# A change to a kernel

A Trainium2 kernel in Tile. Each change is traced through the code before it is run; then its result is given, and at the end why.

## The inputs

From the reference program:

~~~python
D_MODEL = 1024
BATCH = 1
SEQ = 512
DEPTH = 1
SSD_INNER = 2 * D_MODEL
SSD_HEAD_DIM = 64
SSD_HEADS = SSD_INNER // SSD_HEAD_DIM
SSD_GROUPS = 8
SSD_HEADS_PER_GROUP = SSD_HEADS // SSD_GROUPS
SSD_STATE = 128
SSD_CONV = 4
SSD_CHUNK = 128
SSD_CONV_DIM = SSD_INNER + 2 * SSD_GROUPS * SSD_STATE
SC_WIDTH = D_MODEL
SC_KERNEL = 3
N_EXPERTS = 64
TOP_K = 8
N_EXPERT_GROUPS = 8
TOPK_EXPERT_GROUPS = 4
D_EXPERT = 256
ROUTED_SCALE = 2.5
MOE_BLOCK = 128
LN_EPS = 1e-5
RMS_EPS = 1e-5
ALPHA = (2.0 * DEPTH) ** 0.25
BETA = (8.0 * DEPTH) ** -0.25
_IN_SIZES = (SSD_INNER, SSD_CONV_DIM, SSD_HEADS, SC_WIDTH, SC_WIDTH, SC_WIDTH, D_MODEL, D_MODEL)
IN_COLS = int(sum(_IN_SIZES))
IN_SPLITS = [int(v) for v in np.cumsum(_IN_SIZES)[:-1]]
kernel_name = "hybrid_ssd_shortconv_moe_block"
~~~

The reference program's inputs, by name, type and shape:

~~~text
x: float32 [1, 512, 1024]
c: float32 [1, 1024]
w_ada: float32 [1, 1024, 6144]
b_ada: float32 [1, 6144]
w_in: float32 [1, 1024, 11296]
ssd_conv_w: float32 [1, 4, 4096]
ssd_conv_b: float32 [1, 4096]
ssd_dt_bias: float32 [1, 32]
ssd_A_log: float32 [1, 32]
ssd_D: float32 [1, 32]
ssd_norm_w: float32 [1, 2048]
w_ssd_out: float32 [1, 2048, 1024]
sc_conv_w: float32 [1, 3, 1024]
w_sc_out: float32 [1, 1024, 1024]
w_o: float32 [1, 1024, 1024]
ln1_g: float32 [1, 1024]
ln1_b: float32 [1, 1024]
router_w: float32 [1, 1024, 64]
router_bias: float32 [1, 64]
w_gate: float32 [1, 64, 1024, 256]
w_up: float32 [1, 64, 1024, 256]
w_down: float32 [1, 64, 256, 1024]
sh_gate: float32 [1, 1024, 256]
sh_up: float32 [1, 1024, 256]
sh_down: float32 [1, 256, 1024]
ln2_g: float32 [1, 1024]
ln2_b: float32 [1, 1024]
~~~

## The kernel

This version passes the check below. Parts that the changes do not touch are left out, as marked.

~~~python
from contextlib import ExitStack
import concourse.bass as bass
import concourse.tile as tile
from concourse import mybir
from concourse._compat import with_exitstack
F32 = mybir.dt.float32
FR = mybir.dt.float32r
BF = mybir.dt.bfloat16
I32 = mybir.dt.int32
AF = mybir.ActivationFunctionType
OP = mybir.AluOpType
AX = mybir.AxisListType
PSUM = bass.MemoryType.PSUM
DRAM = bass.MemoryType.DRAM
T, D, P = 512, 1024, 128
KD = D // P
NT = T // P
NH, G, NS, HP = 32, 8, 128, 4
E, FE = 64, 256
ALPHA = 2.0 ** 0.25
EPS = 1e-5
NUNIT = 13
C_Z, C_X, C_B, C_C, C_DT = 0, 2048, 4096, 5120, 6144
C_SB, C_SC, C_SH, C_GA, C_GB = 6176, 7200, 8224, 9248, 10272
NCOL = 11296
@with_exitstack
def block_kernel(ctx: ExitStack, tc: tile.TileContext, a, out, dbg=None):
    nc = tc.nc
    dbg = dbg or {}
    V, S, PE, GP, SY = nc.vector, nc.scalar, nc.tensor, nc.gpsimd, nc.sync
    def dump(name, ap):
        if name in dbg:
            SY.dma_start(dbg[name], ap)
    const = ctx.enter_context(tc.tile_pool(name="const", bufs=1))
    up = ctx.enter_context(tc.tile_pool(name="units", bufs=NUNIT))
    dram = ctx.enter_context(tc.tile_pool(name="dram", bufs=1, space=DRAM))
    ps = ctx.enter_context(tc.tile_pool(name="ps", bufs=1, space=PSUM))
    def bank(tag, bufs, dt=F32):
        return ps.tile([P, 512], dt, name="ps_" + tag, tag=tag, bufs=bufs)
    def unit(shape, dt=F32):
        t_ = up.tile([P, 2048], dt, name="u", tag="u")
        if len(shape) == 1:
            return t_
        return t_.rearrange("p (a b) -> p a b", a=shape[0])
    def rw(x):
        return x.bitcast(F32)
    jp = const.tile([P, P], F32, name="jp")
    GP.iota(jp, pattern=[[1, P]], base=0, channel_multiplier=-1, allow_small_or_imprecise_dtypes=True)
    ident = const.tile([P, P], F32, name="ident")
    V.tensor_scalar(ident, jp, 0.0, None, op0=OP.is_equal)
    tri = const.tile([P, P], F32, name="tri")
    V.tensor_scalar(tri, jp, 0.0, None, op0=OP.is_ge)
    ones = const.tile([P, P], F32, name="ones")
    V.memset(ones, 1.0)
    ones_g = const.tile([P, P], F32, name="ones_g")
    V.memset(ones_g, 1.0 / 256.0)
    epsc = const.tile([P, 1], F32, name="epsc")
    V.memset(epsc, EPS)
    def transpose(o, i, n=P):
        return PE.transpose(o, i, ident[:n, :n])
    def matmul3(o, lh, ll, rh, rl, start, stop):
        PE.matmul(o, lh, rh, start=start, stop=False)
        PE.matmul(o, lh, rl, start=False, stop=False)
        PE.matmul(o, ll, rh, start=False, stop=stop)
    def rows_bcast(ap, n, parts=P):
        return bass.AP(tensor=ap.tensor, offset=ap.offset, ap=[[0, parts], [1, n]])
    cv = const.tile([P, P], F32, name="cv")
    SY.dma_start(cv[:8, :], a["c"].rearrange("o (k p) -> (o k) p", p=P))
    cps = bank("tr", 2)
    transpose(cps[:, :8], cv[:8, :], 8)
    cs = const.tile([P, KD], F32, name="cs")
    S.activation(cs, cps[:, :8], AF.Silu)
    x_sb = {}
    ada_cm = tc.tile_pool(name="adap", bufs=2)
    ada_p = ada_cm.__enter__()
    early = tc.tile_pool(name="early", bufs=1)
    ep = early.__enter__()
    for t in range(NT):
        if t % 2 == 0:
            xu = unit([2, D])
        x_sb[t] = xu[:, t % 2]
        SY.dma_start(x_sb[t], a["x"][0, t * P:(t + 1) * P, :])
    mod_d = dram.tile([12, 512], F32, name="mod_d")
    def ada(j0, pool, nm):
        acc = bank("pj", 3)
        for k in range(KD):
            w = unit([2048])
            SY.dma_start(w, a["w_ada"][0, k * P:(k + 1) * P, j0 * 512:(j0 + 4) * 512])
            for j in range(4):
                PE.matmul(acc[32 * j:32 * j + 1, :], cs[:, k:k + 1], w[:, j * 512:(j + 1) * 512],
                          start=(k == 0), stop=(k == KD - 1), tile_position=(0, 32 * j))
        res = pool.tile([P, 512], F32, name=nm, tag=nm)
        bada = pool.tile([P, 512], F32, name=nm, tag=nm)
        V.memset(res, 0.0)
        for j in range(4):
            SY.dma_start(bada[32 * j:32 * j + 1, :], a["b_ada"][:, (j0 + j) * 512:(j0 + j + 1) * 512])
            V.tensor_tensor(res[32 * j:32 * j + 1, :], acc[32 * j:32 * j + 1, :],
                            bada[32 * j:32 * j + 1, :], op=OP.add)
        return res
    def ada_rows(j0):
        res = ada(j0, wkp, "wk")
        for j in range(4):
            SY.dma_start(mod_d[j0 + j:j0 + j + 1, :], res[32 * j:32 * j + 1, :])
    m0 = ada(0, ada_p, "ada")
    mcol_ps = bank("tr", 2)
# ... lines 106 to 108 left out
    sh1 = const.tile([P, KD], F32, name="sh1")
    sc1 = const.tile([P, KD], F32, name="sc1")
# ... lines 111 to 113 left out
    def ln_stats(pool, src):
        st = pool.tile([P, 2, 6], F32, name="bst", bufs=2)
        for i in range(2):
            V.bn_stats(st[:, i, :], src[:, i * 512:(i + 1) * 512])
        mv = pool.tile([P, 2], F32, name="mv", bufs=2)
        V.bn_aggr(mv, st)
        rs = pool.tile([P, 1], F32, name="rs", bufs=2)
        S.activation(rs, mv[:, 1:2], AF.Sqrt, bias=epsc, scale=1.0)
        rstd = pool.tile([P, 1], F32, name="rstd", bufs=2)
        V.reciprocal(rstd, rs)
        return mv[:, 0:1], rstd
    hu = [(unit([4, T], FR), unit([4, T], FR)) for _ in range(2)]
    def hh(k):
        return hu[k // 4][0][:, k % 4, :]
    def hl(k):
        return hu[k // 4][1][:, k % 4, :]
    for t in range(NT):
        mu, rstd = ln_stats(ep, x_sb[t])
        V.tensor_scalar(x_sb[t], x_sb[t], mu, rstd, op0=OP.subtract, op1=OP.mult)
    wdt = ep.tile([P, KD, NH], F32, name="wdt")
    with nc.allow_non_contiguous_dma(reason="narrow columns"):
        SY.dma_start(wdt, a["w_in"][0, :, C_DT:C_DT + NH].rearrange("(k p) n -> p k n", p=P))
    dtp = bank("pj", 3)
    for k in range(KD):
        tp = bank("tr", 2)
        for t in range(NT):
            transpose(tp[:, t * P:(t + 1) * P], x_sb[t][:, k * P:(k + 1) * P])
        hr = ep.tile([P, T], F32, name="hr", bufs=4)
        V.tensor_scalar(hr, tp, sc1[:, k:k + 1], sh1[:, k:k + 1], op0=OP.mult, op1=OP.add)
        S.activation(hh(k), hr, AF.Copy)
        V.tensor_tensor(hl(k), hr, rw(hh(k)), op=OP.subtract)
# ... lines 145 to 147 left out
    dtb = ep.tile([P, NH], F32, name="dtb")
    SY.dma_start(dtb, rows_bcast(a["ssd_dt_bias"], NH))
    alog = ep.tile([P, NH], F32, name="alog")
    SY.dma_start(alog, rows_bcast(a["ssd_A_log"], NH))
    aneg = ep.tile([P, NH], F32, name="aneg")
    S.activation(aneg, alog, AF.Exp)
    V.tensor_scalar(aneg, aneg, -1.0, None, op0=OP.mult)
    dts = ep.tile([P, T], F32, name="dts")
# ... lines 156 to 159 left out
    dt = const.tile([P, NT, NH], F32, name="dt")
    V.tensor_reduce(dt, dtt.rearrange("p (t j h) -> p t h j", t=NT, j=4), axis=AX.X, op=OP.add)
    V.tensor_tensor(dt, dt, dtb[:, None, :].to_broadcast([P, NT, NH]), op=OP.add)
    u = ep.tile([P, NT, NH], F32, name="sp_u")
    S.activation(u, dt, AF.Abs)
    S.activation(u, u, AF.Exp, scale=-1.0)
    w1 = ep.tile([P, NT, NH], F32, name="sp_w")
    V.tensor_scalar(w1, u, 1.0, None, op0=OP.add)
    lw = ep.tile([P, NT, NH], F32, name="sp_l")
    S.activation(lw, w1, AF.Ln)
    er = ep.tile([P, NT, NH], F32, name="sp_e")
    V.tensor_scalar(er, w1, 1.0, None, op0=OP.subtract)
    V.tensor_tensor(er, u, er, op=OP.subtract)
    rc = ep.tile([P, NT, NH], F32, name="sp_r")
    V.reciprocal(rc, w1)
    V.tensor_tensor(er, er, rc, op=OP.mult)
    V.tensor_tensor(lw, lw, er, op=OP.add)
    V.scalar_tensor_tensor(dt, dt, 0.0, lw, op0=OP.max, op1=OP.add)
    dA = ep.tile([P, NT, NH], F32, name="dA")
# ... lines 179 to 182 left out
    acs = const.tile([P, NT, NH], F32, name="acs")
    V.tensor_copy(acs, cps2[:, :P].rearrange("p (t h) -> p t h", t=NT))
    cdec = const.tile([P, NT, NH], F32, name="cdec")
    S.activation(cdec, cps2[:, P:2 * P].rearrange("p (t h) -> p t h", t=NT), AF.Exp)
    sdec = const.tile([P, NT, NH], F32, name="sdec")
# ... lines 188 to 191 left out
    acT = ep.tile([P, P], F32, name="acT")
    V.tensor_copy(acT, atp[:, :P])
    acs_d = dram.tile([NT * NH, P], F32, name="acs_d")
# ... lines 195 to 197 left out
    vr = ep.tile([P, 2, P], F32, name="vr")
# ... lines 199 to 205 left out
    cw = const.tile([P, 4, 32], F32, name="cw")
    V.tensor_copy(cw, vps[:, :P].rearrange("p (k t) -> p k t", k=4))
    vec = const.tile([P, 72], F32, name="vec")
# ... lines 209 to 211 left out
    dall = ep.tile([P, NH], F32, name="dall")
    SY.dma_start(dall, rows_bcast(a["ssd_D"], NH))
    dcol = const.tile([P, 16], F32, name="dcol")
# ... lines 215 to 218 left out
    wsp = ctx.enter_context(tc.tile_pool(name="wsp", bufs=3))
    wkp = ctx.enter_context(tc.tile_pool(name="wk", bufs=6))
    work_cm = tc.tile_pool(name="work", bufs=1)
    work = work_cm.__enter__()
    def wk():
        return wkp.tile([P, T], F32, name="wk")
    def load_cols(w, c0, ncol):
        v = unit([2048])[:, :KD * ncol].rearrange("p (k n) -> p k n", k=KD)
        SY.dma_start(v, w[:, c0:c0 + ncol].rearrange("(k p) n -> p k n", p=P))
        return v
    def split(src):
        n = src.shape[1:]
        hi = wsp.tile([P, *n], FR, name="whi", tag="whi")
        lo = wsp.tile([P, *n], FR, name="wlo", tag="wlo")
        S.activation(hi, src, AF.Copy)
        V.tensor_tensor(lo, src, rw(hi), op=OP.subtract)
        return hi, lo
    def proj(src, o, xh, xl):
        hi, lo = split(src)
        for k in range(KD):
            matmul3(o, hi[:, k, :], lo[:, k, :], xh(k), xl(k), k == 0, k == KD - 1)
    class Cols:
        def __init__(self):
            self.r = {}
        def load(self, c0, n):
            v = load_cols(a["w_in"][0], c0, n * P)
            for i in range(n):
                self.r[c0 + i * P] = v[:, :, i * P:(i + 1) * P]
        def proj(self, c0, o):
            proj(self.r.pop(c0), o, hh, hl)
    win = Cols()
    yst, sst = {}, {}
    def ssd_load(g):
# ... lines 252 to 255 left out
        od = work.tile([P, 2, NT - 1, P], F32, name="od")
# ... lines 257 to 263 left out
    def ssd_proj(g):
        d = sst[g]
        for nm, c0, tl in (("x0", C_X + g * 256, 2 * g), ("x1", C_X + g * 256 + P, 2 * g + 1),
# ... lines 267 to 274 left out
            r = work.tile([P, T], F32, name="xbc", bufs=8)
# ... lines 276 to 278 left out
        for i in range(2):
            o = bank("pj", 3)
            win.proj(C_Z + g * 256 + i * P, o)
            r = work.tile([P, T], F32, name="zs", bufs=4)
# ... lines 283 to 285 left out
    def ssd_core(g):
# ... lines 287 to 292 left out
        def front(c):
            cs_ = slice(c * P, (c + 1) * P)
            last = c == NT - 1
            bc = work.tile([P, HP, P], F32, name="bc", bufs=2)
# ... lines 297 to 304 left out
            X = work.tile([P, HP, 64], F32, name="X", bufs=2)
            V.tensor_tensor(X, tp[:, 0:256].rearrange("p (h q) -> p h q", h=HP),
                            dt[:, c, hs, None].to_broadcast([P, HP, 64]), op=OP.mult)
            cbm = work.tile([P, P], F32, name="cbm", bufs=2)
            V.tensor_tensor(cbm, tp[:, 384:512], tri, op=OP.mult)
            Bt = Xd = None
            if not last:
                Bt = work.tile([P, P], F32, name="Bt", bufs=2)
                S.activation(Bt, tp[:, 256:384], AF.Copy)
                Xd = work.tile([P, HP, 64], F32, name="Xd", bufs=2)
                V.tensor_tensor(Xd, X, sdec[:, c, hs, None].to_broadcast([P, HP, 64]), op=OP.mult)
            e = work.tile([P, HP, P], F32, name="esc", bufs=2)
# ... lines 317 to 323 left out
        yt = work.tile([P, 2, NT, P], F32, name="yt", bufs=1)
        def back(c):
# ... lines 326 to 337 left out
            if c < NT - 1:
                PE.matmul(sp_[:, 0:256], Bt, Xd.rearrange("p h q -> p (h q)"), start=True, stop=True)
                Sn = work.tile([P, 256], F32, name="Sst", bufs=2)
# ... lines 341 to 363 left out
        for i in range(2):
            y = wk()
            V.scalar_tensor_tensor(y, x[i], dcol[:, 2 * g + i:2 * g + i + 1], yp[i], op0=OP.mult, op1=OP.add)
            V.tensor_tensor(y[:, P:], y[:, P:], yt[:, i, 1:].rearrange("p c l -> p (c l)"), op=OP.add)
            V.tensor_tensor(y, y, d["z%d" % i], op=OP.mult)
            sq = wk()
            S.activation(sq, y, AF.Square)
            PE.matmul(ssp, ones_g, sq, start=(i == 0), stop=(i == 1))
            gt.append(y)
        rr = wk()
        S.activation(rr, ssp, AF.Sqrt, bias=epsc, scale=1.0)
        V.reciprocal(rr, rr)
        for i in range(2):
            tl = 2 * g + i
            if tl % 4 == 0:
                d0 = (unit([4, T], FR), unit([4, T], FR))
                for q in range(4):
                    yst[tl + q] = (d0[0][:, q, :], d0[1][:, q, :])
            yh, yl = yst[tl]
            V.scalar_tensor_tensor(gt[i], gt[i], nw[:, tl:tl + 1], rr, op0=OP.mult, op1=OP.mult)
            S.activation(yh, gt[i], AF.Copy)
            V.tensor_tensor(yl, gt[i], rw(yh), op=OP.subtract)
        yield
    yau = [unit([4, T]) for _ in range(2)]
    def ya(j):
        return yau[j // 4][:, j % 4, :]
    def ya_part(qt):
        w = a["w_ssd_out"][0, qt * 512:(qt + 1) * 512]
        for j in range(KD):
            if j % 4 == 0:
                v = unit([4, 512])
                SY.dma_start(v, w[:, j * P:j * P + 512].rearrange("(k p) n -> p k n", p=P))
            o = bank("pj", 3)
            hi, lo = split(v[:, :, (j % 4) * P:(j % 4 + 1) * P])
            for k in range(4):
                yh, yl = yst[4 * qt + k]
                matmul3(o, hi[:, k, :], lo[:, k, :], yh, yl, k == 0, k == 3)
            if qt == 0:
                S.activation(ya(j), o, AF.Copy)
            else:
                V.tensor_tensor(ya(j), ya(j), o, op=OP.add)
            yield
    vst = {}
    def sc_conv(j):
        if j % 2 == 0:
            for base in (C_SC, C_SH, C_SB):
                win.load(base + j * P, 2)
        pc = bank("pj", 3)
        win.proj(C_SC + j * P, pc)
        c_sb = wk()
        S.activation(c_sb, pc, AF.Copy)
        yield
        ph = bank("pj", 3)
        win.proj(C_SH + j * P, ph)
        pr = wk()
        V.tensor_tensor(pr, ph, c_sb, op=OP.mult)
        uu = c_sb
        S.activation(uu, pr, AF.Copy, scale=scw[:, 2, j:j + 1])
        for s in (1, 2):
            V.scalar_tensor_tensor(uu[:, s:], pr[:, :T - s], scw[:, 2 - s, j:j + 1], uu[:, s:],
                                   op0=OP.mult, op1=OP.add)
        yield
        pb = bank("pj", 3)
        win.proj(C_SB + j * P, pb)
        V.tensor_tensor(uu, pb, uu, op=OP.mult)
        if j % 4 == 0:
            d0 = (unit([4, T], FR), unit([4, T], FR))
            for q in range(4):
                vst[j + q] = (d0[0][:, q, :], d0[1][:, q, :])
        vh, vl = vst[j]
        S.activation(vh, uu, AF.Copy)
        V.tensor_tensor(vl, uu, rw(vh), op=OP.subtract)
        yield
    def sc_all():
        for j in range(KD):
            yield from sc_conv(j)
    def drain(g):
        for _ in g:
            pass
    def zipper(*its):
        its = list(its)
        while its:
            for it in list(its):
                try:
                    next(it)
                except StopIteration:
                    its.remove(it)
    ssd_load(0)
    drain(ssd_proj(0))
    for g in range(1, G):
        ssd_load(g)
        its = [ssd_proj(g), ssd_core(g - 1)]
        if g % 2 and g > 1:
            its.append(ya_part(g // 2 - 1))
        zipper(*its)
        if g in (2, 4):
# ... lines 460 to 462 left out
    for _ in core:
        next(sc_g)
    work_cm.__exit__(None, None, None)
    late_cm = tc.tile_pool(name="late", bufs=1)
    late = late_cm.__enter__()
    drain(ya_part(3))
    drain(sc_g)
    mu_ = [(late.tile([P, 4, T], FR, name="mh", bufs=2), late.tile([P, 4, T], FR, name="ml", bufs=2))
           for _ in range(2)]
    for j in range(KD):
        if j % 2 == 0:
            win.load(C_GA + j * P, 2)
            win.load(C_GB + j * P, 2)
            v = load_cols(a["w_sc_out"][0], j * P, 256)
        pg = bank("pj", 3)
        win.proj(C_GA + j * P, pg)
        sg = wk()
        S.activation(sg, pg, AF.Sigmoid)
        V.tensor_tensor(ya(j), ya(j), sg, op=OP.mult)
        pg = bank("pj", 3)
        win.proj(C_GB + j * P, pg)
        sg = wk()
        S.activation(sg, pg, AF.Sigmoid)
        po = bank("pj", 3)
        proj(v[:, :, (j % 2) * P:(j % 2 + 1) * P], po, lambda k: vst[k][0], lambda k: vst[k][1])
        V.tensor_tensor(sg, po, sg, op=OP.mult)
        V.tensor_tensor(sg, sg, ya(j), op=OP.add)
        mh, ml = mu_[j // 4][0][:, j % 4, :], mu_[j // 4][1][:, j % 4, :]
        S.activation(mh, sg, AF.Copy)
        V.tensor_tensor(ml, sg, rw(mh), op=OP.subtract)
    if "mg" in dbg:
        for i in range(2):
            SY.dma_start(dbg["mg"][:, 4 * i:4 * i + 4, :], rw(mu_[i][0]))
    xr = [unit([2, D]) for _ in range(2)]
    def xrow(t):
        return xr[t // 2][:, t % 2]
    for t in range(NT):
        SY.dma_start(xrow(t), a["x"][0, t * P:(t + 1) * P, :])
    def bvec(src):
        v = late.tile([P, D], F32, name="bv", bufs=2)
        SY.dma_start(v, src)
        return v
    def mod_row(j):
        s2 = mod_d[j:j + 1, :]
        return bass.AP(tensor=s2.tensor, offset=s2.offset, ap=[[0, P], [1, D]])
    wo = []
    for q in range(4):
        r = unit([2, D])
        SY.dma_start(r, a["w_o"][0, q * 256:(q + 1) * 256, :].rearrange("(k p) n -> p k n", p=P))
        hi, lo = unit([2, D], FR), unit([2, D], FR)
        for i in range(2):
            S.activation(hi[:, i], r[:, i], AF.Copy)
            V.tensor_tensor(lo[:, i], r[:, i], rw(hi[:, i]), op=OP.subtract)
            wo.append((hi[:, i], lo[:, i]))
    g1b = bvec(mod_row(4))
    mixs = {}
    for t in range(NT):
        ts_ = slice(t * P, (t + 1) * P)
        for n in range(2):
            o = bank("pj", 3)
            ns_ = slice(n * 512, (n + 1) * 512)
            for k in range(KD):
                matmul3(o, mu_[k // 4][0][:, k % 4, ts_], mu_[k // 4][1][:, k % 4, ts_],
                        wo[k][0][:, ns_], wo[k][1][:, ns_], k == 0, k == KD - 1)
            tm = wk()
            V.tensor_tensor(tm, o, g1b[:, ns_], op=OP.mult)
            V.scalar_tensor_tensor(xrow(t)[:, ns_], xrow(t)[:, ns_], ALPHA, tm, op0=OP.mult, op1=OP.add)
    late_cm.__exit__(None, None, None)
    moe = ctx.enter_context(tc.tile_pool(name="moe", bufs=1))
    vecs = {}
    for nm, src in (("ln1_g", rows_bcast(a["ln1_g"], D)), ("ln1_b", rows_bcast(a["ln1_b"], D)),
                    ("sc2", mod_row(8)), ("sh2", mod_row(6))):
        if len(vecs) % 2 == 0:
            vu = unit([2, D])
        vecs[nm] = vu[:, len(vecs) % 2]
        SY.dma_start(vecs[nm], src)
    V.tensor_scalar(vecs["sc2"], vecs["sc2"], 1.0, None, op0=OP.add)
    h2_d = dram.tile([T, D], F32, name="h2_d")
    y_d = dram.tile([T * 8, D], F32, name="y_d")
    iota1 = moe.tile([P, P], BF, name="iota1")
    GP.iota(iota1, pattern=[[1, P]], base=1, channel_multiplier=0, allow_small_or_imprecise_dtypes=True)
    iota_e = moe.tile([P, E], F32, name="iota_e")
    GP.iota(iota_e, pattern=[[1, E]], base=0, channel_multiplier=0, allow_small_or_imprecise_dtypes=True)
    pcol = moe.tile([P, 1], F32, name="pcol")
    GP.iota(pcol, pattern=[[0, 1]], base=0, channel_multiplier=1, allow_small_or_imprecise_dtypes=True)
    stri = moe.tile([P, P], BF, name="stri")
    V.tensor_scalar(stri, jp, 0.0, None, op0=OP.is_gt)
    onesb = moe.tile([P, P], BF, name="onesb")
    V.memset(onesb, 1.0)
    identb = moe.tile([P, P], BF, name="identb")
    V.tensor_copy(identb, ident)
    glt = moe.tile([P, 8, 8], F32, name="glt")
    GP.iota(glt, pattern=[[1, 8], [-1, 8]], base=0, channel_multiplier=0, allow_small_or_imprecise_dtypes=True)
    V.tensor_scalar(glt, glt, 0.0, None, op0=OP.is_gt)
    rwt = moe.tile([P, KD, E], F32, name="rwt")
    SY.dma_start(rwt, a["router_w"][0].rearrange("(p k) e -> p k e", k=KD))
    rbias = moe.tile([P, E], F32, name="rbias")
    SY.dma_start(rbias, rows_bcast(a["router_bias"], E))
    selb = moe.tile([P, NT, E], BF, name="selb")
    posm = moe.tile([P, NT, E], F32, name="posm")
    gate = moe.tile([P, NT, E], F32, name="gate")
    krank = moe.tile([P, NT, E], F32, name="krank")
    NOTOK = 8192.0
    pay = moe.tile([P, NT, E, 12], BF, name="pay")
    V.memset(pay, 0.0)
    def fill_pay(dst, t):
        n = dst.shape[1]
        V.tensor_copy(dst[:, :, 0], pcol.to_broadcast([P, n]))
        V.memset(dst[:, :, 1], float(t * P))
        V.memset(dst[:, :, 2], -NOTOK)
        V.tensor_scalar(dst[:, :, 4], pcol.to_broadcast([P, n]), 8.0, None, op0=OP.mult)
        V.memset(dst[:, :, 5], float(t * 8 * P))
        V.memset(dst[:, :, 7], -NOTOK)
    for t in range(NT):
        fill_pay(pay[:, t], t)
    def split3(dst, g, tmp):
        V.tensor_copy(dst[..., 0], g)
        V.tensor_tensor(tmp, g, dst[..., 0], op=OP.subtract)
        V.tensor_copy(dst[..., 1], tmp)
        V.tensor_tensor(dst[..., 2], tmp, dst[..., 1], op=OP.subtract)
    def load_gu(wg, wu):
        us = []
        for q in range(2):
            r = unit([4, 512])
            for i, w in enumerate((wg, wu)):
                SY.dma_start(r[:, :, i * FE:(i + 1) * FE],
                             w.rearrange("(p k) n -> p k n", k=KD)[:, 4 * q:4 * q + 4, :])
            us.append(r)
        return us
    def load_d(wd):
        r = unit([2, D])
        SY.dma_start(r, wd.rearrange("(p k) n -> p k n", k=2))
        return r
    def split_gu(us):
        return [split(us[q // 2][:, 2 * (q % 2):2 * (q % 2) + 2, :]) for q in range(4)]
    def xsplit(src_ap, nm):
        hi = moe.tile([P, KD, P], FR, name="xth", bufs=2)
        lo = moe.tile([P, KD, P], FR, name="xtl", bufs=2)
        sv = src_ap.rearrange("p (d k) -> p k d", k=KD)
        tps = []
        for q in range(2):
            tp = bank("tr", 2)
            for k in range(4):
                transpose(tp[:, k * P:(k + 1) * P], sv[:, 4 * q + k, :])
            tv = tp.rearrange("p (k n) -> p k n", k=4)
            S.activation(hi[:, 4 * q:4 * q + 4, :], tv, AF.Copy)
            V.tensor_tensor(lo[:, 4 * q:4 * q + 4, :], tv, rw(hi[:, 4 * q:4 * q + 4, :]), op=OP.subtract)
            tps.append(tv)
        return hi, lo, tps
    def gateup(xh, xl, wgu):
        o = bank("pj", 3)
        for k in range(KD):
            wh, wl = wgu[k // 2]
            matmul3(o, xh[:, k, :], xl[:, k, :], wh[:, k % 2, :], wl[:, k % 2, :], k == 0, k == KD - 1)
        sg = moe.tile([P, FE], F32, name="sg", bufs=2)
        S.activation(sg, o[:, :FE], AF.Silu)
        act = moe.tile([P, FE], F32, name="act", bufs=2)
        V.tensor_tensor(act, sg, o[:, FE:], op=OP.mult)
        tp = bank("tr", 2)
        av = act.rearrange("p (f j) -> p j f", j=2)
        for j in range(2):
            transpose(tp[:, j * P:(j + 1) * P], av[:, j, :])
        ah = moe.tile([P, 2, P], FR, name="ah", bufs=2)
        al = moe.tile([P, 2, P], FR, name="al", bufs=2)
        tv = tp[:, :256].rearrange("p (j n) -> p j n", j=2)
        S.activation(ah, tv, AF.Copy)
        V.tensor_tensor(al, tv, rw(ah), op=OP.subtract)
        return ah, al
    def down(ah, al, wdn):
        os_ = []
        for n in range(2):
            o = bank("y", 2)
            for j in range(2):
                wh, wl = wdn[j]
                matmul3(o, ah[:, j, :], al[:, j, :], wh[:, n * 512:(n + 1) * 512],
                        wl[:, n * 512:(n + 1) * 512], j == 0, j == 1)
            os_.append(o)
        return os_
    sgu = None
    ras = [unit([2, D]) for _ in range(2)]
    def ra(t):
        return ras[t // 2][:, t % 2]
    shw = load_gu(a["sh_gate"][0], a["sh_up"][0])
    shd = load_d(a["sh_down"][0])
    for t in range(NT):
        r = xrow(t)
        mu, rstd = ln_stats(moe, r)
        V.tensor_scalar(r, r, mu, rstd, op0=OP.subtract, op1=OP.mult)
        GP.tensor_tensor(r, r, vecs["ln1_g"], op=OP.mult)
        V.tensor_tensor(r, r, vecs["ln1_b"], op=OP.add)
        if t == 0:
            dump("x1", r)
        V.tensor_scalar(ra(t), r, ALPHA, None, op0=OP.mult)
        mu, rstd = ln_stats(moe, r)
        V.tensor_scalar(r, r, mu, rstd, op0=OP.subtract, op1=OP.mult)
        V.tensor_tensor(r, r, vecs["sc2"], op=OP.mult)
        GP.tensor_tensor(r, r, vecs["sh2"], op=OP.add)
        SY.dma_start(h2_d[t * P:(t + 1) * P, :], r)
        xh, xl, tps = xsplit(r, t)
        hr = moe.tile([P, KD, P], F32, name="hrt", tag="ys", bufs=2)
        for q in range(2):
            V.tensor_copy(hr[:, 4 * q:4 * q + 4, :], tps[q])
        lp = bank("st", 1)
        for k in range(KD):
            PE.matmul(lp[:, :E], hr[:, k, :], rwt[:, k, :], start=(k == 0), stop=(k == KD - 1))
        sc = moe.tile([P, E], F32, name="r_sc", bufs=2)
        S.activation(sc, lp[:, :E], AF.Sigmoid)
        bi = moe.tile([P, E], F32, name="r_bi", bufs=1)
        V.tensor_tensor(bi, sc, rbias, op=OP.add)
        srt = moe.tile([P, 8, 8], F32, name="r_srt", bufs=1)
        for g in range(8):
            V.max(srt[:, g, :], bi[:, g * 8:(g + 1) * 8])
        gs = moe.tile([P, 8], F32, name="r_gs", bufs=1)
        V.tensor_tensor(gs, srt[:, :, 0], srt[:, :, 1], op=OP.add)
        gt = moe.tile([P, 8, 8], F32, name="r_gt", bufs=1)
        eq = moe.tile([P, 8, 8], F32, name="r_eq", bufs=1)
        a_, b_ = gs[:, None, :].to_broadcast([P, 8, 8]), gs[:, :, None].to_broadcast([P, 8, 8])
        V.tensor_tensor(gt, a_, b_, op=OP.is_gt)
        V.tensor_tensor(eq, a_, b_, op=OP.is_equal)
        V.tensor_tensor(eq, eq, glt, op=OP.mult)
        V.tensor_tensor(gt, gt, eq, op=OP.add)
        rk = moe.tile([P, 8], F32, name="r_rk", bufs=1)
        V.tensor_reduce(rk, gt, axis=AX.X, op=OP.add)
        V.tensor_scalar(rk, rk, 4.0, 2.0, op0=OP.is_lt, op1=OP.mult)
        V.tensor_scalar(rk, rk, 1.0, 1e38, op0=OP.subtract, op1=OP.mult)
        V.tensor_tensor(bi.rearrange("p (g i) -> p g i", g=8), bi.rearrange("p (g i) -> p g i", g=8),
                        rk[:, :, None].to_broadcast([P, 8, 8]), op=OP.min)
        top = moe.tile([P, 8], F32, name="r_top", bufs=1)
        V.max(top, bi)
        V.match_replace(bi, in_to_replace=top, in_values=bi, imm_value=-3e38)
        sel = moe.tile([P, E], F32, name="r_sel", bufs=1)
        V.tensor_scalar(sel, bi, -2e38, None, op0=OP.is_lt)
        V.tensor_copy(selb[:, t], sel)
        sm = moe.tile([P, 1], F32, name="r_sm", bufs=2)
        V.scalar_tensor_tensor(gate[:, t], sc, 1.0, sel, op0=OP.mult, op1=OP.mult, accum_out=sm)
        V.reciprocal(sm, sm)
        V.tensor_scalar(gate[:, t], gate[:, t], sm, 2.5, op0=OP.mult, op1=OP.mult)
        pp = bank("st", 1)
        for t2 in range(t + 1):
            PE.matmul(pp[:, :E], onesb if t2 < t else stri, selb[:, t2], start=(t2 == 0), stop=(t2 == t))
        V.scalar_tensor_tensor(posm[:, t], pp[:, :E], 1.0, sel, op0=OP.add, op1=OP.mult)
        sT = bank("tr", 2, BF)
        PE.transpose(sT[:E, :P], selb[:, t], identb)
        sTs = moe.tile([E, P], BF, name="r_sT", bufs=2)
        V.tensor_copy(sTs, sT[:E, :P])
        pk = bank("st", 1)
        PE.matmul(pk[:, :E], sTs, stri[:E, :E], start=True, stop=True)
        V.tensor_copy(krank[:, t], pk[:, :E])
        V.tensor_copy(pay[:, t, :, 6], krank[:, t])
        tmp = moe.tile([P, E], F32, name="r_tmp", bufs=1)
        split3(pay[:, t, :, 8:11], gate[:, t], tmp)
        ah, al = gateup(xh, xl, split_gu(shw))
        os_ = down(ah, al, [split(shd[:, j]) for j in range(2)])
        for n in range(2):
            ns_ = slice(n * 512, (n + 1) * 512)
            S.activation(r[:, ns_], os_[n], AF.Copy)
    g2u = unit([2, D])
    g2b = g2u[:, 0]
    SY.dma_start(g2b, mod_row(10))
    for t in range(NT):
        r = xrow(t)
        V.tensor_tensor(r, r, g2b, op=OP.mult)
        V.tensor_tensor(ra(t), ra(t), r, op=OP.add)
    cp = bank("st", 1)
    for t in range(NT):
        PE.matmul(cp[:, :E], onesb, selb[:, t], start=(t == 0), stop=(t == NT - 1))
    cnt = moe.tile([P, E], F32, name="cnt")
    V.tensor_copy(cnt, cp[:, :E])
    xtra = moe.tile([P, E], F32, name="xtra")
    V.tensor_scalar(xtra, cnt, 128.0, None, op0=OP.is_gt)
    for c in (256.0, 384.0):
        V.scalar_tensor_tensor(xtra, cnt, c, xtra, op0=OP.is_gt, op1=OP.add)
    xb = moe.tile([P, E], BF, name="xb")
# ... lines 736 to 738 left out
    xTs = moe.tile([E, P], BF, name="r_sT", bufs=2)
    V.tensor_copy(xTs, xT[:E, :P])
    sp0 = bank("st", 1)
    PE.matmul(sp0[:, :E], xTs, stri[:E, :E], start=True, stop=True)
    ostart = moe.tile([P, E], F32, name="ostart")
    V.tensor_copy(ostart, sp0[:, :E])
    oend = moe.tile([P, E], F32, name="oend")
    V.tensor_tensor(oend, ostart, xtra, op=OP.add)
    nov = moe.tile([P, 1], I32, name="nov")
    V.tensor_copy(nov, oend[:, E - 1:E])
    NXG = 2
    xgs = [moe.tile([P, D], F32, name="xg%d" % i) for i in range(NXG)]
    for xg in xgs:
        GP.memset(xg, 0.0)
    nblk = [0]
    def slots(pcols, pays):
        oh = moe.tile([P, NT, P], BF, name="oh", bufs=2)
        ip = bank("st", 1)
        for t in range(NT):
            V.tensor_scalar(oh[:, t], iota1, pcols(t), None, op0=OP.is_equal)
            PE.matmul(ip[:, :12], oh[:, t], pays(t), start=(t == 0), stop=(t == NT - 1))
        red = moe.tile([P, 3], F32, name="red", bufs=3)
        V.tensor_reduce(red, ip[:, :12].rearrange("p (a b) -> p a b", b=4), axis=AX.X, op=OP.add)
        idx = moe.tile([P, 2], I32, name="idx", bufs=3)
        V.tensor_scalar(idx, red[:, 0:2], NOTOK, None, op0=OP.add)
        xg = xgs[nblk[0] % NXG]
        nblk[0] += 1
        GP.indirect_dma_start(out=xg, out_offset=None, in_=h2_d[:, :],
                              in_offset=bass.IndirectOffsetOnAxis(ap=idx[:, 0:1], axis=0),
                              bounds_check=T - 1, oob_is_err=False)
        return xg, idx, red
    def expert(xg, idx, red, us, ud):
        xh, xl, _ = xsplit(xg, None)
        ah, al = gateup(xh, xl, split_gu(us))
        os_ = down(ah, al, [split(ud[:, j]) for j in range(2)])
        ys = moe.tile([P, D], F32, name="ys", tag="ys", bufs=2)
        for n in range(2):
            S.activation(ys[:, n * 512:(n + 1) * 512], os_[n], AF.Copy, scale=red[:, 2:3])
        GP.indirect_dma_start(out=y_d[:, :],
                              out_offset=bass.IndirectOffsetOnAxis(ap=idx[:, 1:2], axis=0),
                              in_=ys, in_offset=None, bounds_check=T * 8 - 1, oob_is_err=False)
    def eload(e):
        return load_gu(a["w_gate"][0, e], a["w_up"][0, e]), load_d(a["w_down"][0, e])
    for e in range(E):
        us, ud = eload(e)
        xg, idx, red = slots(lambda t: posm[:, t, e:e + 1], lambda t: pay[:, t, e, :])
        expert(xg, idx, red, us, ud)
    def overflow(o):
        m = moe.tile([P, E], F32, name="o_m", bufs=1)
        V.tensor_scalar(m, ostart, o, None, op0=OP.is_le)
        V.scalar_tensor_tensor(m, oend, o, m, op0=OP.is_gt, op1=OP.mult)
        scr = moe.tile([P, NT, E], F32, name="o_s", bufs=1)
        acc = moe.tile([P, 2], F32, name="o_a", bufs=1)
        V.scalar_tensor_tensor(scr[:, 0], m, 1.0, iota_e, op0=OP.mult, op1=OP.mult, accum_out=acc[:, 0:1])
        V.scalar_tensor_tensor(scr[:, 0], m, 1.0, ostart, op0=OP.mult, op1=OP.mult, accum_out=acc[:, 1:2])
        ei = moe.tile([P, 1], I32, name="o_e", bufs=1)
        V.tensor_copy(ei, acc[:, 0:1])
        off = moe.tile([P, 1], F32, name="o_o", bufs=1)
        V.tensor_scalar(off, o, acc[:, 1:2], 1.0, op0=OP.subtract, op1=OP.add)
        V.tensor_scalar(off, off, 128.0, None, op0=OP.mult)
        mb_ = m[:, None, :].to_broadcast([P, NT, E])
        v3 = moe.tile([P, 3, NT], F32, name="o_v", bufs=1)
        for i, src in enumerate((posm, krank, gate)):
            V.tensor_tensor(scr, src, mb_, op=OP.mult)
            V.tensor_reduce(v3[:, i], scr, axis=AX.X, op=OP.add)
        V.tensor_scalar(v3[:, 0], v3[:, 0], off, None, op0=OP.subtract)
        po = moe.tile([P, NT, 12], BF, name="o_p", bufs=1)
        V.tensor_copy(po, pay[:, :, 0, :])
        V.tensor_copy(po[:, :, 6], v3[:, 1])
        tmp = moe.tile([P, NT], F32, name="o_t", bufs=1)
        split3(po[:, :, 8:11], v3[:, 2], tmp)
        er = nc.values_load(ei[0:1, 0:1], engines=[mybir.EngineType.SP], min_val=0, max_val=E - 1)
        ds = bass.ds(er, 1)
        us = load_gu(a["w_gate"][0, ds].rearrange("o d f -> (o d) f"),
                     a["w_up"][0, ds].rearrange("o d f -> (o d) f"))
        ud = load_d(a["w_down"][0, ds].rearrange("o d f -> (o d) f"))
        xg, idx, red = slots(lambda t: v3[:, 0, t:t + 1], lambda t: po[:, t, :])
        expert(xg, idx, red, us, ud)
    ocur = moe.tile([P, 1], F32, name="ocur")
    V.memset(ocur, 0.0)
    nv = nc.values_load(nov[0:1, 0:1], min_val=0, max_val=32)
    with tc.For_i(0, nv, 1):
        overflow(ocur)
        V.tensor_scalar(ocur, ocur, 1.0, None, op0=OP.add)
    l2 = [unit([2, D])]
    ln2g, ln2b = l2[0][:, 0], l2[0][:, 1]
    SY.dma_start(ln2g, rows_bcast(a["ln2_g"], D))
    SY.dma_start(ln2b, rows_bcast(a["ln2_b"], D))
    g2u = unit([2, D])
    g2b = g2u[:, 0]
    SY.dma_start(g2b, mod_row(10))
    yv = y_d.rearrange("(t p k) d -> t p k d", t=NT, k=8)
    for t in range(NT):
        s_ = None
        for q in range(4):
            yr = unit([2, D])
            SY.dma_start(yr, yv[t][:, 2 * q:2 * q + 2, :])
            V.tensor_tensor(yr[:, 0], yr[:, 0], yr[:, 1], op=OP.add)
            if s_ is not None:
                V.tensor_tensor(yr[:, 0], yr[:, 0], s_, op=OP.add)
            s_ = yr[:, 0]
        V.tensor_tensor(s_, s_, g2b, op=OP.mult)
        V.tensor_tensor(s_, s_, ra(t), op=OP.add)
        mu, rstd = ln_stats(moe, s_)
        V.tensor_scalar(s_, s_, mu, rstd, op0=OP.subtract, op1=OP.mult)
        V.tensor_tensor(s_, s_, ln2g, op=OP.mult)
        V.tensor_tensor(s_, s_, ln2b, op=OP.add)
        SY.dma_start(out[0, t * P:(t + 1) * P, :], s_)
_INS = ["x", "c", "w_ada", "b_ada", "w_in", "ssd_conv_w", "ssd_conv_b", "ssd_dt_bias", "ssd_A_log", "ssd_D",
        "ssd_norm_w", "w_ssd_out", "sc_conv_w", "w_sc_out", "w_o", "ln1_g", "ln1_b", "router_w",
        "router_bias", "w_gate", "w_up", "w_down", "sh_gate", "sh_up", "sh_down", "ln2_g", "ln2_b"]
def kernel(**inputs):
# ... lines 851 to 855 left out
    for name in _INS:
        v = np.ascontiguousarray(inputs[name])
        arrays["in_%s_dram" % name] = v
        args[name] = nc.dram_tensor("in_%s_dram" % name, v.shape, mybir.dt.from_np(v.dtype),
                                    kind="ExternalInput").ap()
    out = nc.dram_tensor("out_0_dram", (1, T, D), F32, kind="ExternalOutput").ap()
    with tile.TileContext(nc) as tc:
        block_kernel(tc, args, out)
    r = run_bass_kernel_spmd(nc, [arrays], core_ids=[0])
    return r.results[0]["out_0_dram"]
~~~

## The check

Each version is built for the chip and then run in the instruction-level simulator with its race detector on. The run must end, and the outputs must be finite and agree with the reference within bounds. A version can fail by a data race, a semaphore race, a deadlock, NaN or inf, wrong values, a read of memory that it has not written, or a refusal by the build. The simulator fills memory that was never written with NaN and refuses most reads of bytes that still belong to an earlier tile. Tile gives a tile its slot at its first write; tiles of one tag take their slots in the order in which the code first writes them, while other ready work may be reordered; a deadlock over slots is found when the kernel is built.

## Change 1, to the kernel above

~~~diff
--- before.py
+++ after.py
@@ -19,7 +19,8 @@
 E, FE = 64, 256
 ALPHA = 2.0 ** 0.25
 EPS = 1e-5
-NUNIT = 13
+NUNIT = 14
+NOVS = 9
 C_Z, C_X, C_B, C_C, C_DT = 0, 2048, 4096, 5120, 6144
 C_SB, C_SC, C_SH, C_GA, C_GB = 6176, 7200, 8224, 9248, 10272
 NCOL = 11296
@@ -469,11 +470,11 @@
     drain(sc_g)
     mu_ = [(late.tile([P, 4, T], FR, name="mh", bufs=2), late.tile([P, 4, T], FR, name="ml", bufs=2))
            for _ in range(2)]
+    sgb = [unit([4, T]) for _ in range(2)]
     for j in range(KD):
         if j % 2 == 0:
             win.load(C_GA + j * P, 2)
             win.load(C_GB + j * P, 2)
-            v = load_cols(a["w_sc_out"][0], j * P, 256)
         pg = bank("pj", 3)
         win.proj(C_GA + j * P, pg)
         sg = wk()
@@ -481,15 +482,43 @@
         V.tensor_tensor(ya(j), ya(j), sg, op=OP.mult)
         pg = bank("pj", 3)
         win.proj(C_GB + j * P, pg)
-        sg = wk()
-        S.activation(sg, pg, AF.Sigmoid)
+        S.activation(sgb[j // 4][:, j % 4, :], pg, AF.Sigmoid)
+    def bvec(src):
+        v = late.tile([P, D], F32, name="bv", bufs=1)
+        SY.dma_start(v, src)
+        return v
+    def mod_row(j):
+        s2 = mod_d[j:j + 1, :]
+        return bass.AP(tensor=s2.tensor, offset=s2.offset, ap=[[0, P], [1, D]])
+    wo = []
+    scv = [load_cols(a["w_sc_out"][0], 0, 256)]
+    g1b = bvec(mod_row(4))
+    xr = []
+    for j in range(KD):
+        if j % 2 == 0:
+            if j + 2 < KD:
+                scv.append(load_cols(a["w_sc_out"][0], (j + 2) * P, 256))
+            v = scv[j // 2]
         po = bank("pj", 3)
         proj(v[:, :, (j % 2) * P:(j % 2 + 1) * P], po, lambda k: vst[k][0], lambda k: vst[k][1])
-        V.tensor_tensor(sg, po, sg, op=OP.mult)
+        sg = wk()
+        V.tensor_tensor(sg, po, sgb[j // 4][:, j % 4, :], op=OP.mult)
         V.tensor_tensor(sg, sg, ya(j), op=OP.add)
         mh, ml = mu_[j // 4][0][:, j % 4, :], mu_[j // 4][1][:, j % 4, :]
         S.activation(mh, sg, AF.Copy)
         V.tensor_tensor(ml, sg, rw(mh), op=OP.subtract)
+        if j % 2 == 0:
+            q = j // 2
+            r = unit([2, D])
+            SY.dma_start(r, a["w_o"][0, q * 256:(q + 1) * 256, :].rearrange("(k p) n -> p k n", p=P))
+            if q < 3:
+                hi, lo = unit([2, D], FR), unit([2, D], FR)
+            else:
+                hi, lo = late.tile([P, 2, D], FR, name="woh"), late.tile([P, 2, D], FR, name="wol")
+        i = j % 2
+        S.activation(hi[:, i], r[:, i], AF.Copy)
+        V.tensor_tensor(lo[:, i], r[:, i], rw(hi[:, i]), op=OP.subtract)
+        wo.append((hi[:, i], lo[:, i]))
     if "mg" in dbg:
         for i in range(2):
             SY.dma_start(dbg["mg"][:, 4 * i:4 * i + 4, :], rw(mu_[i][0]))
@@ -498,24 +527,14 @@
         return xr[t // 2][:, t % 2]
     for t in range(NT):
         SY.dma_start(xrow(t), a["x"][0, t * P:(t + 1) * P, :])
-    def bvec(src):
-        v = late.tile([P, D], F32, name="bv", bufs=2)
-        SY.dma_start(v, src)
-        return v
-    def mod_row(j):
-        s2 = mod_d[j:j + 1, :]
-        return bass.AP(tensor=s2.tensor, offset=s2.offset, ap=[[0, P], [1, D]])
-    wo = []
-    for q in range(4):
-        r = unit([2, D])
-        SY.dma_start(r, a["w_o"][0, q * 256:(q + 1) * 256, :].rearrange("(k p) n -> p k n", p=P))
-        hi, lo = unit([2, D], FR), unit([2, D], FR)
-        for i in range(2):
-            S.activation(hi[:, i], r[:, i], AF.Copy)
-            V.tensor_tensor(lo[:, i], r[:, i], rw(hi[:, i]), op=OP.subtract)
-            wo.append((hi[:, i], lo[:, i]))
-    g1b = bvec(mod_row(4))
-    mixs = {}
+    vecs = {}
+    for nm, src in (("ln1_g", rows_bcast(a["ln1_g"], D)), ("ln1_b", rows_bcast(a["ln1_b"], D)),
+                    ("sc2", mod_row(8)), ("sh2", mod_row(6))):
+        if len(vecs) % 2 == 0:
+            vu = unit([2, D])
+        vecs[nm] = vu[:, len(vecs) % 2]
+        SY.dma_start(vecs[nm], src)
+    GP.tensor_scalar(vecs["sc2"], vecs["sc2"], 1.0, None, op0=OP.add)
     for t in range(NT):
         ts_ = slice(t * P, (t + 1) * P)
         for n in range(2):
@@ -529,14 +548,6 @@
             V.scalar_tensor_tensor(xrow(t)[:, ns_], xrow(t)[:, ns_], ALPHA, tm, op0=OP.mult, op1=OP.add)
     late_cm.__exit__(None, None, None)
     moe = ctx.enter_context(tc.tile_pool(name="moe", bufs=1))
-    vecs = {}
-    for nm, src in (("ln1_g", rows_bcast(a["ln1_g"], D)), ("ln1_b", rows_bcast(a["ln1_b"], D)),
-                    ("sc2", mod_row(8)), ("sh2", mod_row(6))):
-        if len(vecs) % 2 == 0:
-            vu = unit([2, D])
-        vecs[nm] = vu[:, len(vecs) % 2]
-        SY.dma_start(vecs[nm], src)
-    V.tensor_scalar(vecs["sc2"], vecs["sc2"], 1.0, None, op0=OP.add)
     h2_d = dram.tile([T, D], F32, name="h2_d")
     y_d = dram.tile([T * 8, D], F32, name="y_d")
     iota1 = moe.tile([P, P], BF, name="iota1")
@@ -595,9 +606,9 @@
         return r
     def split_gu(us):
         return [split(us[q // 2][:, 2 * (q % 2):2 * (q % 2) + 2, :]) for q in range(4)]
-    def xsplit(src_ap, nm):
-        hi = moe.tile([P, KD, P], FR, name="xth", bufs=2)
-        lo = moe.tile([P, KD, P], FR, name="xtl", bufs=2)
+    def xsplit(src_ap):
+        xu = unit([2, D], FR)
+        hi, lo = (xu[:, i].rearrange("p (k n) -> p k n", k=KD) for i in range(2))
         sv = src_ap.rearrange("p (d k) -> p k d", k=KD)
         tps = []
         for q in range(2):
@@ -614,6 +625,8 @@
         for k in range(KD):
             wh, wl = wgu[k // 2]
             matmul3(o, xh[:, k, :], xl[:, k, :], wh[:, k % 2, :], wl[:, k % 2, :], k == 0, k == KD - 1)
+        return act_t(o)
+    def act_t(o):
         sg = moe.tile([P, FE], F32, name="sg", bufs=2)
         S.activation(sg, o[:, :FE], AF.Silu)
         act = moe.tile([P, FE], F32, name="act", bufs=2)
@@ -622,8 +635,8 @@
         av = act.rearrange("p (f j) -> p j f", j=2)
         for j in range(2):
             transpose(tp[:, j * P:(j + 1) * P], av[:, j, :])
-        ah = moe.tile([P, 2, P], FR, name="ah", bufs=2)
-        al = moe.tile([P, 2, P], FR, name="al", bufs=2)
+        aw = wkp.tile([P, 4, P], FR, name="wkr", tag="wk")
+        ah, al = aw[:, 0:2], aw[:, 2:4]
         tv = tp[:, :256].rearrange("p (j n) -> p j n", j=2)
         S.activation(ah, tv, AF.Copy)
         V.tensor_tensor(al, tv, rw(ah), op=OP.subtract)
@@ -638,30 +651,34 @@
                         wl[:, n * 512:(n + 1) * 512], j == 0, j == 1)
             os_.append(o)
         return os_
-    sgu = None
     ras = [unit([2, D]) for _ in range(2)]
     def ra(t):
         return ras[t // 2][:, t % 2]
+    def norm(r):
+        mu, rstd = ln_stats(moe, r)
+        nb = moe.tile([P, 1], F32, name="nb", bufs=2)
+        V.scalar_tensor_tensor(nb, mu, -1.0, rstd, op0=OP.mult, op1=OP.mult)
+        S.activation(r, r, AF.Identity, bias=nb, scale=rstd)
     shw = load_gu(a["sh_gate"][0], a["sh_up"][0])
     shd = load_d(a["sh_down"][0])
+    xts = []
     for t in range(NT):
         r = xrow(t)
-        mu, rstd = ln_stats(moe, r)
-        V.tensor_scalar(r, r, mu, rstd, op0=OP.subtract, op1=OP.mult)
-        GP.tensor_tensor(r, r, vecs["ln1_g"], op=OP.mult)
+        norm(r)
+        V.tensor_tensor(r, r, vecs["ln1_g"], op=OP.mult)
         V.tensor_tensor(r, r, vecs["ln1_b"], op=OP.add)
         if t == 0:
             dump("x1", r)
-        V.tensor_scalar(ra(t), r, ALPHA, None, op0=OP.mult)
-        mu, rstd = ln_stats(moe, r)
-        V.tensor_scalar(r, r, mu, rstd, op0=OP.subtract, op1=OP.mult)
+        S.activation(ra(t), r, AF.Copy, scale=ALPHA)
+        norm(r)
         V.tensor_tensor(r, r, vecs["sc2"], op=OP.mult)
-        GP.tensor_tensor(r, r, vecs["sh2"], op=OP.add)
+        V.tensor_tensor(r, r, vecs["sh2"], op=OP.add)
         SY.dma_start(h2_d[t * P:(t + 1) * P, :], r)
-        xh, xl, tps = xsplit(r, t)
+        xh, xl, tps = xsplit(r)
+        xts.append((xh, xl))
         hr = moe.tile([P, KD, P], F32, name="hrt", tag="ys", bufs=2)
         for q in range(2):
-            V.tensor_copy(hr[:, 4 * q:4 * q + 4, :], tps[q])
+            S.activation(hr[:, 4 * q:4 * q + 4, :], tps[q], AF.Copy)
         lp = bank("st", 1)
         for k in range(KD):
             PE.matmul(lp[:, :E], hr[:, k, :], rwt[:, k, :], start=(k == 0), stop=(k == KD - 1))
@@ -711,18 +728,27 @@
         V.tensor_copy(pay[:, t, :, 6], krank[:, t])
         tmp = moe.tile([P, E], F32, name="r_tmp", bufs=1)
         split3(pay[:, t, :, 8:11], gate[:, t], tmp)
-        ah, al = gateup(xh, xl, split_gu(shw))
-        os_ = down(ah, al, [split(shd[:, j]) for j in range(2)])
-        for n in range(2):
-            ns_ = slice(n * 512, (n + 1) * 512)
-            S.activation(r[:, ns_], os_[n], AF.Copy)
     g2u = unit([2, D])
     g2b = g2u[:, 0]
     SY.dma_start(g2b, mod_row(10))
-    for t in range(NT):
-        r = xrow(t)
-        V.tensor_tensor(r, r, g2b, op=OP.mult)
-        V.tensor_tensor(ra(t), ra(t), r, op=OP.add)
+    so = [bank("pj", 3) for _ in range(3)] + [bank("st", 1)]
+    for q, (wh, wl) in enumerate(split_gu(shw)):
+        for t in range(NT):
+            for k in (2 * q, 2 * q + 1):
+                matmul3(so[t], xts[t][0][:, k, :], xts[t][1][:, k, :], wh[:, k % 2, :], wl[:, k % 2, :],
+                        k == 0, k == KD - 1)
+    sas = [act_t(so[t]) for t in range(NT)]
+    wdn = [split(shd[:, j]) for j in range(2)]
+    for t in range(NT):
+        os_ = down(*sas[t], wdn)
+        for n in range(2):
+            ns_ = slice(n * 512, (n + 1) * 512)
+            tm = wk()
+            V.tensor_tensor(tm, os_[n], g2b[:, ns_], op=OP.mult)
+            GP.tensor_tensor(ra(t)[:, ns_], ra(t)[:, ns_], tm, op=OP.add)
+    dump("posm", posm)
+    dump("gate", gate)
+    dump("krank", krank)
     cp = bank("st", 1)
     for t in range(NT):
         PE.matmul(cp[:, :E], onesb, selb[:, t], start=(t == 0), stop=(t == NT - 1))
@@ -745,7 +771,7 @@
     oend = moe.tile([P, E], F32, name="oend")
     V.tensor_tensor(oend, ostart, xtra, op=OP.add)
     nov = moe.tile([P, 1], I32, name="nov")
-    V.tensor_copy(nov, oend[:, E - 1:E])
+    V.tensor_scalar(nov, oend[:, E - 1:E], float(NOVS), 0.0, op0=OP.subtract, op1=OP.max)
     NXG = 2
     xgs = [moe.tile([P, D], F32, name="xg%d" % i) for i in range(NXG)]
     for xg in xgs:
@@ -768,7 +794,7 @@
                               bounds_check=T - 1, oob_is_err=False)
         return xg, idx, red
     def expert(xg, idx, red, us, ud):
-        xh, xl, _ = xsplit(xg, None)
+        xh, xl, _ = xsplit(xg)
         ah, al = gateup(xh, xl, split_gu(us))
         os_ = down(ah, al, [split(ud[:, j]) for j in range(2)])
         ys = moe.tile([P, D], F32, name="ys", tag="ys", bufs=2)
@@ -816,6 +842,9 @@
         expert(xg, idx, red, us, ud)
     ocur = moe.tile([P, 1], F32, name="ocur")
     V.memset(ocur, 0.0)
+    for o in range(NOVS):
+        overflow(ocur)
+        V.tensor_scalar(ocur, ocur, 1.0, None, op0=OP.add)
     nv = nc.values_load(nov[0:1, 0:1], min_val=0, max_val=32)
     with tc.For_i(0, nv, 1):
         overflow(ocur)
~~~

### Trace

1. The diff, in its order.
- `NUNIT` goes 13 to 14 and `NOVS = 9` is new: tag `u`, 8192 B per slot.
- The gate loop stores both sigmoids (`sgb`, two units). `w_sc_out` moves to a second loop with `scv`, which also splits `w_o`. The last pair goes to `late` as `woh`, `wol`; `bv` drops to one buffer.
- `vecs` load before the mix, and `sc2` gets its +1 on GpSimd.
- `xsplit` takes one unit instead of `xth`/`xtl`. `act_t` takes one `wk` slot for `ah`, `al`.
- `norm` uses ScalarE Identity. `ra` scaling and the `hr` copy move to ScalarE; two GpSimd ops move to VectorE.
- The shared expert runs after routing over three `pj` banks and one `st` bank.
- `nov` becomes max(total − 9, 0), and nine `overflow` calls run statically.

2. Units in the gate loop. Live on entry: `hu` 4, `yau` 2, `vst` 4, which is 10. At j=0 the GA and GB loads make 12 and `sgb[0]` makes 13. At j=2 the old pair is gone, so 13 again. At j=4 two loads make 13 and `sgb[1]` makes 14. At j=6 the loads take the slots of the j=4 pair, whose last readers are the j=5 splits. Those splits need no later unit.

3. Units in the second loop. `hu` is over after j=7 of the first loop. Base: `vst` 4, `yau` 2, `sgb` 2 = 8. At j=0, `scv[0]`, `scv[1]`, r0, hi0, lo0 give 13. At j=2, `scv[0]` and r0 are gone: 8 + `scv[1]` + hi0 + lo0 = 11, then `scv[2]` 12, r1 13, hi1 14, lo1 15.

4. Fifteen against 14: is this a cycle? The write of lo1 is `V.tensor_tensor(lo[:, i], ...)` at i=0. What frees a slot is the j=3 `split` of `scv[1]`, its last read. That split writes `whi`/`wlo` and needs no new unit, and neither its operands nor the PE work behind its `wsp` slots depend on lo1. The next first write of tag `u` in code order is `scv[3]` at j=4, so the tag order puts nothing between. The split may be placed ahead as other ready work, although it also sits on VectorE. The wait is therefore not circular, provided that reordering happens as the task states it.

5. Later trips. After j=3, `sgb[0]`, `yau[0]`, `scv[1]`, r1 are free: 4 + 1 + 1 + `scv[2]` + four wo = 11. At j=4, `scv[3]` 12, r2 13, hi2 14, lo2 waits for the j=5 split of `scv[2]`, the same shape. At j=6: 4 + 1 + 1 + `scv[3]` + six wo = 13, r3 = 14, and hi3, lo3 lie in `late`. This fits exactly.

6. Units from the mix to the shared expert. Six wo, two `xr`, two `vecs` = 10; `shw`, `shd` = 13; `ras[0]` = 14. The first `xsplit` unit waits for wo, whose readers are earlier matmuls. At t=3: `xr` 1, `vecs` 2, `ras` 2, `shw` 2, `shd` 1, `xts` 4 = 12, and `g2u` makes 13. An expert needs 3 + 1 beside `ras`.

7. Space with `late` open, in bytes. Units 114688, `wsp` 3·2·4096 = 24576, `wk` 12288. Printed const tiles: eleven of 512 = 5632, four padded to 32 = 128, `vec` 288, `dcol` 64, so 6112. `late`: `mh`/`ml` 32768, `bv` 4096, `woh`+`wol` 16384 = 53248. The sum is 210912 against about 208 KiB, as the Trainium skill's SBUF page gives the usable size. That leaves about 1,900, less any const tile on an unprinted line. The `moe` pool gains only `nb` and loses 20 KiB.

8. Space with `work` open. The printed work tiles add to 48128, with about 55,200 left beside const, `wsp`, `wk` and 14 units. `ssd_core`, `ssd_load`, `ssd_proj`, `front` and `back` are partly left out, so this total cannot be formed.

9. The shared expert's PSUM. Could one accumulation group clear another? `so` has four separate banks, three `pj` and one `st`. Each opens at k=0 (q=0) and stops at k=7 (q=3). The PSUM page of the Trainium skill confines a `first_mm` clear to its own bank, so interleaving over t is safe. Banks total 3+2+2+1 = 8. `cp` takes `st` only after `act_t(so[3])` has read it.

10. Can `split_gu(shw)` block? The fourth `whi` needs the first released, by q=0 matmuls that read only split 0 and the `xts` units. They can run. `sas` holds four of six `wk` slots and `tm` uses the other two. `wdn` holds two of three `wsp` pairs. No circle forms.

11. Legality. `GP.tensor_tensor(ra..., tm)` and the GpSimd `tensor_scalar` have SBUF operands only. PSUM sources stay with ScalarE and VectorE. The view `aw` has 512 fp32r elements, the `wk` slot size. `xu[:, i]` has 1024 = 8·128 elements.

12. Values. `nb = -mu*rstd`, and Identity gives x·rstd − mu·rstd, the former result up to rounding. The Trainium skill gives ScalarE's affine as fused fp32 and lists identity among the budget-1 functions. `ra + tm` equals the former sum. `xts` keeps each h2 split while later t run, each in its own unit.

13. Does a static overflow call with no block do harm? If o ≥ total, m is zero, ei = 0 and off = (o+1)·128 ≥ 128. `v3[:,0]` is −off, and `iota1` runs 1 to 128, so nothing matches. `red` = 0 and idx = 8192, above both 511 and 4095, so gather and scatter skip. `xg` holds finite earlier rows and `ys` is finite times 0. After nine calls `ocur` = 9, and the loop runs total − 9 or 0 times, so every block is done once.

14. New early reads. `g1b` reads `mod_d` rows 4 and 5, `vecs` rows 6 to 9. These rows come from `ada_rows`, called on partly unprinted lines before this point. `vecs` is in `up`, so closing `late` does not touch it.

15. Weighing. Nothing followed to the end fails. The riskiest new access is the first write of lo1 (and lo2), fifteenth on 14 slots; it is closed by the next trip's `split(v...)`, which frees `scv` without needing a unit. Behind it stand the narrow `late` total and the unseen work total. The forecast is a pass.

Verdict before the run: it passes the check (chance of passing: 77 in 100).

### Result

The version passed the check.

## Why change 1 passed

A near version deadlocked:

~~~text
DeadlockException: Deadlock detected!
Tile u_5295 (needed by I-5296, InstDMACopy from kernel.py::228) is waiting for a slot of tag 'u' (without tag= or offset=, a tile's tag is its name) of pool 'units' (bufs=13); all of that tag's slots are held by u_168, u_169, u_170, u_171, u_373, u_374, u_3985, u_3986, u_4602, u_4603, u_4907, u_4908, u_5293.
If the tiles on a line above must be live at the same time, raise bufs= for their tag or give some of them another tag.
  line 895, in kernel: with tile.TileContext(nc) as tc:
~~~

From that version to this one:

~~~diff
--- before.py
+++ after.py
@@ -20,5 +20,5 @@
 ALPHA = 2.0 ** 0.25
 EPS = 1e-5
-NUNIT = 13
+NUNIT = 14
 NOVS = 9
 C_Z, C_X, C_B, C_C, C_DT = 0, 2048, 4096, 5120, 6144
@@ -607,8 +607,7 @@
     def split_gu(us):
         return [split(us[q // 2][:, 2 * (q % 2):2 * (q % 2) + 2, :]) for q in range(4)]
-    def xsplit(src_ap, dst=None):
-        if dst is None:
-            dst = (moe.tile([P, KD, P], FR, name="xth", bufs=2), moe.tile([P, KD, P], FR, name="xtl", bufs=2))
-        hi, lo = dst
+    def xsplit(src_ap):
+        xu = unit([2, D], FR)
+        hi, lo = (xu[:, i].rearrange("p (k n) -> p k n", k=KD) for i in range(2))
         sv = src_ap.rearrange("p (d k) -> p k d", k=KD)
         tps = []
@@ -676,8 +675,5 @@
         V.tensor_tensor(r, r, vecs["sh2"], op=OP.add)
         SY.dma_start(h2_d[t * P:(t + 1) * P, :], r)
-        if t % 2 == 0:
-            xu = (unit([2, D], FR), unit([2, D], FR))
-        xt = [u_[:, t % 2].rearrange("p (k n) -> p k n", k=KD) for u_ in xu]
-        xh, xl, tps = xsplit(r, xt)
+        xh, xl, tps = xsplit(r)
         xts.append((xh, xl))
         hr = moe.tile([P, KD, P], F32, name="hrt", tag="ys", bufs=2)
~~~

The place that decides between 13 and 14 slots is the gate loop at j=6. Ten units are pinned: four of `hu`, two of `yau`, four of `vst`. `sgb` adds two once `sgb[1]` has been written at j=4. `win.load(C_GA + j * P, 2)` and `win.load(C_GB + j * P, 2)` then need the last two, so 14 in all, and `NUNIT = 14` supplies them.

The near version had `NUNIT = 13`. Its message lists 13 holders, with `u_5295` waiting for a DMA. By creation order they are likely `hu` (u_168 to u_171), `yau` (u_373, u_374), `vst` (u_3985, u_3986, u_4602, u_4603), `sgb` (u_4907, u_4908) and the GA load u_5293, with the GB load as u_5295. The message does not name them.

None of the twelve is released early: `hu` is read by every later `win.proj`, `vst` and `sgb` by the second loop, `yau` by both. At j=7 `win.proj(C_GA + j * P, pg)` still needs the GA unit. The GB projection of j=6 needs the missing load, and `sgb[0]` cannot be released before the second loop. At j=4 `sgb[1]` could still take a slot freed by the j=5 splits.

The deciding rule comes from the message: tiles of one tag that must be live at the same time must not outnumber `bufs`. The `xsplit` rewrite lies after the point of the deadlock. A deadlock at build gives no program.

On a chip. No chip run of this version is shown, and a pass in the simulator leaves that open.

The trace in hindsight. The forecast was right, and step 2 decided it: ten units on entry, `sgb[1]` as the fourteenth, and the j=6 loads reusing the j=4 pair's slots, which keeps the peak at 14. The near message confirms that this place needs more than 13.

One clause of step 1 is false: the gate loop does not store both sigmoids. The GA sigmoid goes to a `wk` tile and is multiplied into `ya(j)` at once, and only the GB sigmoid is kept in `sgb`. The counts do not rest on that clause, since `sgb` is two units either way. Recounted: 210912 B with `late` open, about 1,900 B left, 48128 B of printed work tiles.

Step 15 put the risk on lo1 instead. The build settles that doubt, since the fifteenth tile here, lo1, waits for a split that needs no unit and does not depend on lo1, and it settles the space doubts. Step 8 could not form its total; step 14 rested on the partly unprinted `ada_rows` calls. The margin of about 1,900 B of step 7 allowed for unprinted const tiles.

To carry over. When results are kept in pool tiles across a whole loop, count the tag's live tiles at the loop's last reload, after the last kept tile has taken its slot. Then ask of any excess tile whether the read that frees a slot can run without it.
